# A change to a kernel

A Trainium2 kernel in raw Bass. Each change is traced through the code before it is run; then its result is given, and at the end why.

## The inputs

From the reference program:

~~~python
D_MODEL = 1024
BATCH = 1
SEQ = 128
DEPTH = 2
DEC_BATCH = 1
DEC_SEQ = 512
PAST_LEN = 128
GRID_W = 64
N_EVEN = (DEPTH + 1) // 2
N_ODD = DEPTH // 2
N_MOD = 6
RMS_EPS = 1e-6
ROPE_THETA = 10000.0
NEG_INF = -1e30
Q_BLOCK = 128
CONV_DIM = 512
CONV_W = 3
HEAD_DIM_B = 64
N_HEADS_B = 8
N_KV_B = 2
WINDOW = 128
BAND_BLOCK = 128
EVEN_IN = 3 * CONV_DIM + (N_HEADS_B + 2 * N_KV_B) * HEAD_DIM_B
EVEN_OUT = CONV_DIM + N_HEADS_B * HEAD_DIM_B
N_HEADS_C = 8
Q_LORA = 384
KV_LORA = 256
NOPE_C = 64
ROPE_C = 32
V_DIM_C = 64
MLA_SCALE = (NOPE_C + ROPE_C) ** -0.5
CHUNK = 128
N_GROUPS_D = 4
GROUP_DIM_D = 128
D_D = N_GROUPS_D * GROUP_DIM_D
ODD_IN = Q_LORA + KV_LORA + ROPE_C + 2 * D_D
ODD_OUT = N_HEADS_C * V_DIM_C + D_D
PEER_HEADS = 8
PEER_DK = 256
N_KEYS = 128
N_EXPERTS = N_KEYS * N_KEYS
PEER_TOPK = 16
PEER_BLOCK = 128
kernel_name = "hybrid_diffusion_prefix_step"
~~~

The reference program's inputs, by name, type and shape:

~~~text
x_prompt: float32 [1, 128, 1024]
x_sample: float32 [1, 512, 1024]
cache_attn_k: float32 [1, 1, 128, 2, 64]
cache_attn_v: float32 [1, 1, 128, 2, 64]
cache_mla_ckv: float32 [1, 1, 128, 256]
cache_mla_krope: float32 [1, 1, 128, 32]
c: float32 [1, 1024]
c_ctx: float32 [1024]
w_mod: float32 [2, 1024, 6144]
b_mod: float32 [2, 6144]
g_norm1: float32 [2, 1024]
g_norm2: float32 [2, 1024]
ev_w_in: float32 [1, 1024, 2304]
ev_conv_w: float32 [1, 3, 512]
ev_sink: float32 [1, 8]
ev_w_out: float32 [1, 1024, 1024]
od_w_in: float32 [1, 1024, 1696]
od_g_qnorm: float32 [1, 384]
od_w_uq: float32 [1, 384, 768]
od_g_kvnorm: float32 [1, 256]
od_w_ukv: float32 [1, 256, 1024]
od_g_sgu: float32 [1, 512]
od_w_spatial: float32 [1, 4, 128, 128]
od_b_spatial: float32 [1, 4, 128]
od_w_out: float32 [1, 1024, 1024]
peer_wq: float32 [2, 1024, 2048]
peer_subkeys: float32 [2, 8, 2, 128, 128]
peer_u: float32 [2, 16384, 1024]
peer_v: float32 [2, 16384, 1024]
g_final: float32 [1024]
~~~

## The kernel

This version passes the check below. Parts that the changes do not touch are left out, as marked.

~~~python
import concourse.bass as bass
from concourse import mybir
from contextlib import ExitStack
P = 128
D, KD = 1024, 8
NP_TOK, NL_TOK = 128, 512
T, NT = 640, 5
HALF = 320
NKEY, PICKS = 128, 128
NH = 8
EPS = 1e-6
SCALE_B, SCALE_C = 64.0 ** -0.5, 96.0 ** -0.5
SPLIT, FOUND = 8, 8
GROUP = 4
NEG = -1.0e30
def plan():
    chunks, products = [], []
    def add(layer, kind, n, made=1, size=1024, together=False):
# ... lines 19 to 40 left out
def slots():
    slot, before, loads, had = [], [], [], {}
    start = {l: next(n for n, c in enumerate(CHUNKS) if c[:2] == (l, "u")) for l in range(2)}
    for n, chunk in enumerate(CHUNKS):
        w = (n - start[chunk[0]]) % SPLIT
        last, count = had.get(w, (None, 0))
# ... lines 47 to 56 left out
def build(nc, a):
    F, R, U32, BF = mybir.dt.float32, mybir.dt.float32r, mybir.dt.uint32, mybir.dt.bfloat16
    ALU, ACT, AX = mybir.AluOpType, mybir.ActivationFunctionType, mybir.AxisListType
    ctx = ExitStack()
    with ctx:
# ... lines 62 to 64 left out
        end = [base]
        def at(name, shape, off, dt=F):
            return nc.alloc_sbuf_tensor_at(name, shape, dt, offset=off)
        def sb(name, shape, dt=F):
# ... lines 69 to 73 left out
            off = end[0]
            end[0] += (size + 31) // 32 * 32
            return at(name, shape, off, dt)
        def sem(name):
            return ctx.enter_context(nc.semaphore(name))
        SPOTS = NKEY * P * NL_TOK
        BY_DVE = 10
        FIRST_MOD = 16
        x = sb("x", [P, KD, T])
        act_at = end[0]
# ... lines 84 to 87 left out
        w_lo = at("w_lo", [P, SPLIT, 1024], end[0] - SPLIT * 4096, R)
        ident = sb("ident", [P, P])
        ones = sb("ones", [P, P])
        iota = sb("iota", [P, P])
        iota_b = sb("iota_b", [P, P], BF)
        mask_at = end[0]
        mask = sb("mask", [P, 384])
        perm = sb("perm", [P, P])
        rope_at = end[0]
        rope = sb("rope", [P, 2, NL_TOK])
# ... lines 98 to 102 left out
        sink = sb("sink", [P, NH])
# ... lines 104 to 106 left out
        ss = sb("ss", [P, 8])
        c_cols = sb("c_cols", [P, KD, 2])
        tok = sb("tok", [P, 1])
# ... lines 110 to 115 stand in the diff
        a_out = sb("a_out", [P, 2, T])
        work = end[0]
        room = base + slab_bytes - work
# ... lines 119 to 127 left out
        vv = at("vv", [P, NT, 512], work + 20480)
# ... lines 129 to 131 left out
        ckv_old = at("ckv_old", [P, 2, P], work + 45568)
        kr = at("kr", [32, T], work + 46592)
        kr_rope = at("kr_rope", [32, 2, NL_TOK], work + 49152)
# ... lines 135 to 141 stand in the diff
        ckv_hi = at("ckv_hi", [P, 2, 768], act_at + 15360, R)
        ckv_lo = at("ckv_lo", [P, 2, 768], act_at + 21504, R)
        k_head = at("k_head", [96, 2, 768], act_at + 27648)
        q_head = at("q_head", [96, 2, T], act_at + 33792)
        c_all = at("c_all", [P, 2, D], work + 54272)
        w_mod = at("w_mod", [P, BY_DVE, D], act_at)
# ... lines 148 to 151 left out
        w_mod_v = [at(f"w_mod_v{i}", [P, D], act_at + 32768 + 4096 * i) for i in range(2)]
        w_mod_u = at("w_mod_u", [P, 4, D], work + 16384)
        unread_u = at("unread_u", [P, 2, D], work + 32768)
        unread = at("unread", [P, D], a_out_at)
        scores = at("scores", [P, NT, 16, NKEY], work)
        subk = at("subk", [P, 16, NKEY], work + 40960)
        cand = at("cand", [P, NH, 16, 16], work + 40960)
# ... lines 159 to 164 stand in the diff
        part_f = at("part_f", [P, NH, 16], work + 53760)
        gate_v = at("gate_v", [P, NT - 1, PICKS], work + 8192)
# ... lines 167 to 173 stand in the diff
        p_los = at("p_los", [P, SPLIT, NL_TOK], act_at + 16384, R)
        found = at("found", [P, FOUND, D], work + 16384)
        total = at("total", [P, D], a_out_at)
        unread_v = at("unread_v", [P, D], tmp_at)
        where = at("where", [P, 2, PICKS], work + 45056)
        where_i = at("where_i", [P, 2, PICKS], rope_at, U32)
        pick_act = at("pick_act", [P, PICKS], rope_at + 1024)
        part_now = at("part_now", [P, 8], rope_at + 1536)
        p_out = [at("p_out0", [P, 512], mask_at), at("p_out1", [P, 512], rope_at + 2048)]
        l_out = [at(f"l_out{i}", [P, NL_TOK], a_out_at + 2048 * i) for i in range(2)]
# ... lines 184 to 188 left out
        aux = [ctx.enter_context(nc.psum_tensor(f"aux{i}", [P, 2, 512], F)) for i in range(2)]
        const_in = sem("const_in")
        const1_in, cache_in, cache1_in = sem("const1_in"), sem("cache_in"), sem("cache1_in")
# ... lines 192 to 202 left out
        mod_v_in = [sem(f"mod_v_in{i}") for i in range(2)]
# ... lines 204 to 208 left out
        h_ready, hi_ready, lo_ready = sem("h_ready"), sem("hi_ready"), sem("lo_ready")
        rope_done, rope_applied = sem("rope_done"), sem("rope_applied")
        s_done, s_read = sem("s_done"), sem("s_read")
# ... lines 212 to 218 stand in the diff
        subk_in = sem("subk_in")
        shifted, exp_done, picks_ready = sem("shifted"), sem("exp_done"), sem("picks_ready")
        zero_ready, zero_out = sem("zero_ready"), [sem(f"zero_out{l}") for l in range(2)]
# ... lines 222 to 235 left out
        MODS_U = 16
        MODS_AT = 14 * SPLIT
        MODS_LATE = 8
        MODS_B, MODS_D, MODS_C = range(16, 26), range(26, 32), range(32, 40)
# ... lines 240 to 249 stand in the diff
        UM = {l: product_at(l, "u") for l in range(2)}
        IN = {l: product_at(l, "in") for l in range(2)}
        DZV = product_at(1, "dzv")
# ... lines 253 to 257 left out
        NUNIT = NT * NH
        OCTETS = PICKS // 8
        FOURS = NKEY // GROUP
        V_BANKS = [(b, h) for b in ("aux1", "aux0", "acc0", "acc1") for h in range(2)]
        ADDS = [("latent", k) for k in range(4)] + [("prompt", k) for k in range(4)] + \
               [(side, k) for k in range(4, KD) for side in ("latent", "prompt")]
# ... lines 264 to 272 left out
        def s_bank(u):
            return aux[0][:, u % 2, :]
# ... lines 275 to 281 left out
        def wait(eng, s, value):
            if not isinstance(value, int) or value > 0:
# ... lines 284 to 288 left out
        def input_by_both(l, c):
            return SPLIT_BOTH * l + c - LATE + 1
        def value_by_both(l, c):
            return SPLIT_BOTH * l + NKEY - LATE + c + 1
        def last_use(n):
# ... lines 294 to 296 left out
            if kind == "u":
                return made_p, NKEY // GROUP * layer + i // GROUP + 1
            return made, past
        def v_bank(dt):
            name, h = V_BANKS[dt]
            return {"aux1": aux[1], "aux0": aux[0], "acc0": acc[0], "acc1": acc[1]}[name][:, h, :]
# ... lines 303 to 320 left out
        def _(sp):
            def load_chunk(n):
                if BEFORE[n] is not None:
                    sp.wait_ge(*last_use(BEFORE[n]))
                sp.dma_start(landing(SLOT[n], CHUNKS[n][3]), source(n)).then_inc(raw_in[SLOT[n]], 16)
            for n in range(2):
                load_chunk(n)
            for n in range(BY_DVE):
                if n < FIRST_MOD - BY_DVE:
                    sp.dma_start(w_mod0[:, n], a["w_mod0"][n]).then_inc(mod_in[BY_DVE + n], 16)
                sp.dma_start(w_mod[:, n], a["w_mod"][0, n]).then_inc(mod_in[n], 16)
            def used(tile):
                return tile + 1 - (FIRST_MOD - BY_DVE)
            for l in range(2):
                for n in range(0 if l else 1, len(CHUNKS)):
                    if CHUNKS[n][0] == l and CHUNKS[n][1] not in ("u", "v"):
                        if n >= 2:
                            load_chunk(n)
                        if l == 0 and n in B_BESIDE:
                            for k in MODS_B[2 * (n - 1):2 * n]:
                                if n > 1:
                                    sp.wait_ge(mod_used, used(k - 2))
                                sp.dma_start(w_mod_b[:, k % 2], a["w_mod"][0, k]).then_inc(mod_b_in[k % 2], 16)
                        if l == 0 and n in D_BESIDE:
                            i = D_BESIDE.index(n)
                            if i == 0:
                                sp.wait_ge(lo_ready, KD)
                            if i >= 2:
                                sp.wait_ge(mod_used, used(MODS_D[i - 2]))
                            sp.dma_start(w_mod_d[i % 2][:], a["w_mod"][0, MODS_D[i]]).then_inc(mod_d_in[i % 2], 16)
                        if l == 0 and n in C_BESIDE:
                            for i in range(*C_BESIDE[n]):
                                if i == 0:
                                    sp.wait_ge(pv_done, NUNIT)
                                    sp.wait_ge(conv_ready, 4)
                                    sp.wait_ge(state_out, 32)
                                if i >= 3:
                                    sp.wait_ge(mod_used, used(MODS_C[i - 3]))
                                sp.dma_start(w_mod_c[:, i % 3], a["w_mod"][0, MODS_C[i]]).then_inc(mod_c_in[i % 3], 16)
                def load_inputs(i, u):
                    if isinstance(i, int) and i == 0:
                        sp.wait_ge(*last_use(BEFORE[UC[l] + u]))
                    else:
                        sp.wait_ge(made_p, FOURS * l + u // GROUP - 1 + 2 * i)
                    sp.dma_start(landing(u), a["u"][l, bass.ds(u + SPLIT * i, 1)].rearrange("o p n -> (o p) n"))\
                      .then_inc(raw_in[u], 16)
                def load_modulation(t):
                    if t >= 4:
                        sp.wait_ge(mod_u_used, t - 3)
                    rows = a["w_mod"][0, 40 + t] if t < MODS_LATE else a["w_mod"][1, t - MODS_LATE]
                    sp.dma_start(w_mod_u[:, t % 4, :], rows).then_inc(mod_u_in[t % 4], 16)
                for u in range(SPLIT):
                    load_inputs(0, u)
                with sp.Fori(1, MODS_AT // SPLIT if l == 0 else BODIES) as i:
                    for u in range(SPLIT):
                        load_inputs(i, u)
                if l == 0:
                    sp.wait_ge(shifted, NT)
# ... lines 379 to 383 left out
                    for t in range(NKEY - MODS_AT + 4, MODS_LATE + MODS_U):
                        load_modulation(t)
                def load_values(c, u):
                    slot = u
                    sp.dma_start(landing(slot), a["v"][l, bass.ds(c, 1)].rearrange("o p n -> (o p) n"))\
                      .then_inc(raw_in[slot], 16)
                def load_ag(c, u):
                    if not (isinstance(c, int) and c < 4):
                        sp.wait_ge(p_lo, NKEY * l + c - 3)
                    for w, rows in enumerate((a["act_s"][l, bass.ds(c, 1), :, P:T], gate_rows[l][bass.ds(c, 1)])):
                        sp.dma_start(ag[:, u % 4, w], rows.rearrange("o p n -> (o p) n")).then_inc(ag_in[u % 4], 16)
                for u in range(GROUP):
                    sp.wait_ge(*last_use(BEFORE[VC[l] + u]))
                    load_values(u, u)
                for t in range(NT - 1):
                    sp.wait_ge(spots_out[t], 16 * PICKS * (l + 1))
                for s in range(2):
                    sp.wait_ge(a_st[s], 16 * (A_ALL[s] * l + SPLIT // 2))
                for u in range(GROUP):
                    load_ag(u, u)
                for u in range(GROUP, SPLIT):
                    sp.wait_ge(*last_use(BEFORE[VC[l] + u]))
# ... lines 406 to 416 stand in the diff
                        sp.wait_ge(v_done, NKEY * l - SPLIT + u + 1 + SPLIT * i)
                        load_values(u + SPLIT * i, u)
                        if l == 0 and u in (0, 4):
                            sp.wait_ge(mod_v_used, 2 * i + u // 4 - 1)
                            sp.dma_start(w_mod_v[u // 4][:], a["w_mod"][1, bass.ds(MODS_U + u // 4 + 2 * i, 1)]
                                         .rearrange("o p n -> (o p) n")).then_inc(mod_v_in[u // 4], 16)
            for k in range(KD):
                sp.wait_ge(y_ready, k + 1)
                sp.dma_start(a["y"][:, k, :], y[:, k, :]).then_inc(y_out, 16)
            sp.wait_ge(y_out, 16 * KD)
            sp.wait_ge(state_out, 16 * 4)
        @block.gpsimd
        def _(pool):
# ... lines 430 to 438 left out
            def split_loop(l):
                first = UC[l]
                with pool.Fori(0, LATE // SPLIT) as i:
# ... lines 442 to 482 left out
            for l in range(2):
                if l:
                    pool.wait_ge(mod_v_used, 48 - MODS_U)
# ... lines 486 to 495 left out
        def _(pe):
# ... lines 497 to 660 left out
            def out_and_route(l):
# ... lines 662 to 665 left out
                def keys(i):
# ... lines 667 to 670 left out
                    if n >= 2:
                        pe.wait_ge(sc_read, n - 1)
# ... lines 673 to 682 left out
            def experts(l):
# ... lines 684 to 703 left out
                def four_chunks(c, i, far, split, split_value):
                    for j in range(GROUP + 1):
                        if j < GROUP:
# ... lines 707 to 709 left out
                        else:
                            steps = prompt_steps(c // GROUP + far // GROUP * i, c % SPLIT, c // GROUP % 2)
                        for _ in steps:
# ... lines 713 to 717 left out
                def early(i):
                    for c in (0, GROUP):
                        four_chunks(c, i, SPLIT, lo_done, by_pool)
                def late(i):
                    for c in (LATE, LATE + GROUP):
# ... lines 723 to 726 left out
                with pe.Fori(1, LATE // SPLIT) as i:
                    early(i)
                with pe.Fori(0, (NKEY - LATE) // SPLIT) as i:
# ... lines 730 to 739 left out
                def values(i, first=False, past=SPLIT):
                    for u in range(past):
                        chunk_ready(i, u)
                        for dt in range(KD):
                            if first and u == 0 and dt == 0:
                                pe.wait_ge(sc_read, 16 * (l + 1))
# ... lines 746 to 752 left out
                values(0, first=True)
                with pe.Fori(1, BODIES - 1) as i:
                    values(i)
                values(BODIES - 1, past=GROUP)
                for u in range(GROUP, SPLIT):
                    chunk_ready(BODIES - 1, u)
                for dt in range(KD):
                    for u in range(GROUP, SPLIT):
# ... lines 761 to 786 left out
            pe.wait_ge(const1_in, 16 * N_CONST1)
            for t in range(NT):
                pe.wait_ge(vv_ready, t + 1)
# ... lines 790 to 798 stand in the diff
            pe.matmul(aux[1][0:32, 1, :], perm[0:32, 96:128], kr[:, NP_TOK:T],
                      start=True, stop=True).then_inc(rope_done, 1)
            pe.wait_ge(lat_lo, 5)
# ... lines 802 to 805 left out
            flat0 = [b[:].rearrange("p a n -> p (a n)") for b in (aux[0], acc[0])]
            flat1 = aux[1][:].rearrange("p a n -> p (a n)")
            def head_product(h, which):
# ... lines 809 to 816 left out
                for half in range(2):
                    mm = linear(acc[1][0:width, half, 0:cols], w, width, kt, hi, lo,
                                slice(half * cols, (half + 1) * cols), off)
                mm.then_inc(made, 1)
            def head_turn(h):
                has_taken(pe, HEAD + 2 * h)
                pe.matmul(acc[1][0:96, 0, :], perm[0:96, 0:96], q_head[:, h % 2, NP_TOK:T],
# ... lines 824 to 844 left out
            for v in range(NUNIT):
                h, b = divmod(v, NT)
                if h + 1 < NH:
# ... lines 848 to 872 left out
        def _(act):
            act.dma_start(c_cols[:], a["c_cols"]).then_inc(c_cols_in, 16)
            act.dma_start(c_all[:], a["c_all"]).then_inc(c_in, 16)
            act.dma_start(ones[:], a["ones"]).then_inc(ones_in, 16)
# ... lines 877 to 881 left out
            for dst, name in ((b_mod, "b_mod"), (g_norm, "g_norm"), (ident, "ident"), (iota, "iota"),
                              (mask, "mask"), (perm, "perm0"), (rope, "rope0"),
                              (sink, "sink"), (conv_w, "conv_w"), (g_small, "g_small")):
                act.dma_start(dst[:], a[name]).then_inc(const_in, 16)
# ... lines 886 to 902 left out
            def high(n):
                l, row = n // 2, (0, 3)[n % 2]
                for k in range(KD):
                    act.wait_ge(h_ready, KD * n + k + 1)
                    for c, cols in ((0, slice(0, P)), (1, slice(P, T))):
                        h = tmp[:, k % 2, cols]
# ... lines 909 to 911 left out
                    act.activation(a_hi[:, k, :], tmp[:, k % 2, :], ACT.Copy).then_inc(hi_ready, 1)
# ... lines 913 to 945 left out
            def store_zeros(l, n):
                if n == 0:
                    act.wait_ge(zero_ready, l + 1)
                keys = slice(NKEY // ZEROS * n, NKEY // ZEROS * (n + 1))
                act.dma_start(gate_rows[l][keys].rearrange("e p t -> p e t"),
                              zeros[l][:].unsqueeze(1).to_broadcast([P, NKEY // ZEROS, NL_TOK]))\
                   .then_inc(zero_out[l], 16)
            for u in range(NUNIT + 4):
                if u % 2 == 0 and u // 2 < ZEROS:
                    store_zeros(0, u // 2)
                if 3 <= u < NUNIT + 3:
# ... lines 957 to 961 left out
                    act.activation(pt_sb[:, v % 2, 0:n], aux[1][:, 0, 0:n], ACT.Copy).then_inc(pt_ready, 1)
                if u >= 4:
                    v = u - 4
                    j, s, b = UNITS0[v]
                    rows = slice(64 * s, 64 * s + 64)
                    act.wait_ge(pv_done, v + 1)
                    act.activation(y[rows, 4 + j, b * P:(b + 1) * P], aux[1][rows, 1, 0:P], ACT.Copy)\
                       .then_inc(pv_read, 1)
                if conv_done(u - 3) is not None:
# ... lines 971 to 978 left out
                if u in MIXED_AT:
                    k = MIXED_AT.index(u)
# ... lines 981 to 985 left out
            def out_and_route(l):
                act.wait_ge(pv_read, NUNIT * (l + 1))
                act.dma_start(subk[:], a["subk"][l]).then_inc(subk_in, 16)
# ... lines 989 to 995 stand in the diff
                if l == 0:
                    act.wait_ge(mod_used, MODS_D.stop - (FIRST_MOD - BY_DVE))
# ... lines 998 to 1001 left out
                for i in range(16):
# ... lines 1003 to 1005 left out
                    take(m, halves(tmp[:, i % 2, :]), feature(m))
            def experts(l):
# ... lines 1008 to 1015 left out
                def prompt(g, k):
                    act.wait_ge(made_p, FOURS * l + g + 1)
                    if not (isinstance(g, int) and g < 2 and l == 0):
# ... lines 1019 to 1025 left out
                def group(g, i, splits):
                    for j in range(GROUP):
                        c = GROUP * g + j
                        m0 = UM[l] + c
                        activation(c % 2, m0, m0 + 1 + SPLIT * i, A_ALL[c % 2] * l + c // 2 + 4 * i,
                                   m0 // 2 + 1 + 4 * i, SPLIT * i + c)
                        if splits:
                            for k in ((), (0,), (1,), (2, 3))[j]:
                                high_u(GROUP * (g + 1) + k, i)
                    prompt(g + 2 * i, g % 2)
                def exponentials(n):
                    act.wait_ge(shifted, NT * l + n + 1)
                    gate_in = picks[:, 2, ROUTED[n], :]
                    act.activation(gate_in, gate_in, ACT.Exp).then_inc(exp_done, 1)
                def bodies(first, past):
# ... lines 1041 to 1051 stand in the diff
                group(30, 0, True)
                def high_v(i, u):
                    slot = u
                    act.wait_ge(raw_in[slot], 16 * LOADS[VC[l] + u] + 16 * i)
                    act.activation(w_hi[:, slot, :], landing(slot), ACT.Copy).then_inc(hi_v, 1)
                def high_p(i, u):
                    n = NKEY * l + u + SPLIT * i
                    act.wait_ge(p_made, n + 1)
                    if isinstance(i, int) and i == 0:
# ... lines 1061 to 1064 left out
                for c in range(NKEY - GROUP, NKEY):
# ... lines 1066 to 1080 left out
                        high_v(i, u)
            out_and_route(0)
            experts(0)
# ... lines 1084 to 1091 stand in the diff
            high(2)
            for i in range(3):
                m, n = DZV + i, min(2, NT - 2 * i)
                take(m, vv[:, 2 * i:2 * i + n, :], acc[m % 2][:, 0:n, :], ACT.Gelu_apprx_tanh)
# ... lines 1096 to 1098 left out
            for t in range(NT):
                if t:
                    act.wait_ge(ss_ready, t)
                act.activation(rstd[:, 0:512], vv[:, t, :], ACT.Square, accum_out=ss[:, t:t + 1])\
# ... lines 1103 to 1147 left out
            flat0 = [b[:].rearrange("p a n -> p (a n)") for b in (aux[0], acc[0])]
            flat1 = aux[1][:].rearrange("p a n -> p (a n)")
# ... lines 1150 to 1156 left out
            for u in range(NUNIT + 2):
                if u >= 2:
# ... lines 1159 to 1161 left out
                    rows = slice(64 * (h % 2), 64 * (h % 2) + 64)
                    if h + 1 < NH and b in (0, 2):
# ... lines 1164 to 1184 left out
        def _(dve):
            steps = [0]
            def note(ins):
                ins.then_inc(dve_step, 1)
                steps[0] += 1
            def settle():
                dve.wait_ge(dve_step, steps[0])
            def step(ins):
                note(ins)
                settle()
# ... lines 1195 to 1202 left out
            def add_square(k):
# ... lines 1204 to 1207 left out
                dve.tensor_tensor(rstd[:], rstd[:], tmp[:, q % 2, :], ALU.add).then_inc(sq_used, 1)
# ... lines 1209 to 1219 left out
            def add_to_x(k, l, row, banks, free):
                parts = [(slice(0, P), banks[0][:, 0:P], 0), (slice(P, HALF), banks[0][:, P:HALF], 1),
                         (slice(HALF, T), banks[1][:, 0:HALF], 1)]
                for i, (cols, src, c) in enumerate(parts):
                    ins = dve.scalar_tensor_tensor(x[:, k, cols], src, mod[:, l, KD * row + k, c:c + 1],
# ... lines 1225 to 1282 left out
            def conv_in(j):
# ... lines 1284 to 1289 left out
                note(dve.tensor_tensor(u_pad[:, 1:129], bank[:, 0, 0:P], gate_c[:, 0:P], ALU.mult))
                note(dve.tensor_tensor(u_pad[:, 131:323], bank[:, 0, P:HALF], gate_c[:, P:HALF], ALU.mult))
# ... lines 1292 to 1299 left out
            def conv_out(j):
                has_taken(dve, IN[0] + 6 + 3 * j)
                note(dve.tensor_tensor(y[:, j, 0:P], y[:, j, 0:P], conv[:, 0:P], ALU.mult))
# ... lines 1303 to 1307 left out
            for u in range(NUNIT + 3):
                if u - 2 in MIXED_AT:
                    low_part(MIXED_AT.index(u - 2), 1)
# ... lines 1311 to 1318 left out
                if u < NUNIT:
# ... lines 1320 to 1325 left out
                    if b > 0:
                        note(ins)
                        skip = P * (local(b)[0] - b)
                        ins = dve.scalar_tensor_tensor(s_sb[:, u % 4, P:n], s_bank(u)[:, P:n], SCALE_B,
# ... lines 1330 to 1332 left out
                    step(dve.reduce_max(st[:, 0:1], s_sb[:, u % 4, 0:n], AX.X))
                    dve.tensor_scalar(st[:, 1:2], st[:, 0:1], sink[:, hd:hd + 1], -1.0, ALU.max, ALU.mult)\
                       .then_inc(neg_ready, 1)
                for after, piece in enumerate((conv_in, conv_sum, conv_out)):
                    c = conv_done(u - 4 - after)
                    if c is not None and c % 3 == 2:
                        piece(c // 3)
                if u in D_AT:
                    i = D_AT.index(u)
                    modulate_next(MODS_D[i], w_mod_d[i % 2][:], mod_d_in[i % 2], i // 2 + 1)
            def out_and_route(l):
# ... lines 1344 to 1367 left out
                for i in range(16):
                    n = 16 * l + i
                    dve.wait_ge(sc_done, n + 1)
# ... lines 1371 to 1377 stand in the diff
                    for h in range(heads):
                        note(dve.max(values[:, h, r], data(h)))
                    settle()
                    spend()
                    for h in range(heads):
                        note(dve.max_index(indices[:, h, r], values[:, h, r], data(h)))
                    settle()
                    spend()
                    if half == 0:
                        for h in range(heads):
                            note(dve.match_replace(data(h), values[:, h, r], data(h), NEG))
                        settle()
                        spend()
            def low_u(l, c):
                dve.wait_ge(hi_v, input_by_both(l, c))
                dve.tensor_tensor(w_lo[:, c % SPLIT, :], landing(c % SPLIT), w_hi[:, c % SPLIT, :].bitcast(F),
# ... lines 1394 to 1400 stand in the diff
                        lows[0] += 1
                def spend(us):
                    if spent[0] is not None:
# ... lines 1404 to 1420 stand in the diff
                        step(dve.tensor_tensor(cand[:], part_f[:].unsqueeze(3).to_broadcast(four),
                                               iota[:, 0:16].unsqueeze(1).unsqueeze(1).to_broadcast(four),
                                               ALU.is_equal))
                        spend(3.1)
                        step(dve.tensor_tensor(cand[:], cand[:],
                                               side[1][:, :, s, :].unsqueeze(2).to_broadcast(four), ALU.mult))
                        step(dve.tensor_reduce(picks[:, s, t, :].rearrange("p (h k) -> p h k", h=NH), cand[:],
                                               AX.X, ALU.add))
                        spend(4.6)
                    gate = picks[:, 2, t, :].rearrange("p (h k) -> p h k", h=NH)
# ... lines 1431 to 1439 stand in the diff
                    step(dve.tensor_reduce(sums, every, AX.X, ALU.add))
                    step(dve.reciprocal(sums, sums))
                    step(dve.tensor_tensor(every, every, sums.unsqueeze(2).to_broadcast([P, NH, 16]), ALU.mult))
                def place_gates(t):
                    share(t)
                    expert, gate, total = some[:], picks[:, 2, t, :], gate_v[:, t - 1, :]
                    note(dve.tensor_copy(total, gate))
                    note(dve.memset(repeated[:], 0.0))
                    step(dve.scalar_tensor_tensor(expert, picks[:, 1, t, :], float(P), picks[:, 0, t, :],
                                                  ALU.mult, ALU.add))
                    spend(1.5)
                    for h in range(1, NH):
# ... lines 1452 to 1466 stand in the diff
                    step(dve.tensor_scalar(aside[:], iota[:], asides[:, t - 1:t], None, ALU.add))
                    step(dve.tensor_tensor(aside[:], aside[:], spot[:], ALU.subtract))
                    step(dve.tensor_tensor(aside[:], aside[:], repeated[:], ALU.mult))
                    step(dve.tensor_tensor(spot[:], spot[:], aside[:], ALU.add))
                    dve.tensor_copy(spot_i[:, t - 1, :], spot[:]).then_inc(spots_ready, 1)
# ... lines 1472 to 1482 stand in the diff
                place_gates(4)
                share(0)
# ... lines 1485 to 1493 left out
                for c in range(lows[0], NKEY):
# ... lines 1495 to 1497 left out
                if l == 0:
                    for t in range(NKEY - MODS_AT, MODS_LATE + MODS_U):
                        modulate_u(t)
                    dve.wait_ge(mod_u_used, MODS_LATE + MODS_U)
# ... lines 1502 to 1508 left out
            def experts(l):
# ... lines 1510 to 1519 left out
                def modulate_v(i, s):
                    dve.wait_ge(mod_v_in[s], 16 + 16 * i)
                    for c in range(2):
                        wait(dve, mod_v_sum, 2 * s + c + 4 * i)
                        dve.tensor_tensor_reduce(out=unread_v[:], in0=w_mod_v[s][:], in1=c_all[:, c, :], scale=1.0,
                                                 scalar=0.0, op0=ALU.mult, op1=ALU.add,
                                                 accum_out=mod_v[:, s, c:c + 1]).then_inc(mod_v_sum, 1)
                    dve.wait_ge(mod_v_sum, 2 * s + 2 + 4 * i)
                    dve.tensor_copy(mod[:, 1, bass.ds(MODS_U + s + 2 * i, 1), :], mod_v[:, s:s + 1, :])\
                       .then_inc(mod_v_used, 1)
# ... lines 1530 to 1534 left out
                def parts(q, half):
                    dve.wait_ge(act_in[half], 64 * (OCTETS * l + 1) + 64 * q)
                    cols = slice(4 * half, 4 * half + 4)
                    dve.tensor_tensor(part_now[:, cols], pick_act[:, bass.ds(8 * q + 4 * half, 4)],
                                      picks[:, 2, 0, bass.ds(8 * q + 4 * half, 4)], ALU.mult)\
                       .then_inc(part_ready, 1)
                    dve.wait_ge(part_ready, 2 * OCTETS * l + half + 1 + 2 * q)
                def add_row(q, half, j, first=False):
                    k = PICKS * l + 4 * half + j + SPLIT * q
                    u = 4 * half + j
# ... lines 1545 to 1548 left out
                           .then_inc(added, 1)
                    else:
                        dve.scalar_tensor_tensor(total[:], found[:, u, :], part_now[:, u:u + 1], total[:],
# ... lines 1552 to 1559 stand in the diff
                        add_row(q, half, u % 4, first and u % 4 == 0)
                    low_p(i, u)
                    if not (isinstance(i, int) and i == 0):
# ... lines 1563 to 1567 left out
                def body(i):
                    for u in range(SPLIT):
                        half = (u // 4 + 1) % 2
                        chunk(i, u, i - 1 if half else i, half)
# ... lines 1572 to 1582 left out
                for n, (side, k) in enumerate(ADDS):
                    if side == "latent":
# ... lines 1585 to 1588 left out
                        cols, src, c = slice(P, T), v_bank(k), 1
                    else:
                        dve.wait_ge(total_turned, l + 1)
                        cols, src, c = slice(0, P), v_bank(k // 4)[:, k % 4 * P:(k % 4 + 1) * P], 0
                    dve.scalar_tensor_tensor(x[:, k, cols], src, mod[:, l, 40 + k, c:c + 1], x[:, k, cols],
                                             ALU.mult, ALU.add).then_inc(v_taken, 1)
                    if side == "prompt" and k >= 2:
                        add_square(k - 1)
                dve.wait_ge(v_taken, 16 * (l + 1))
                if l == 0:
                    dve.wait_ge(mod_v_used, 48 - MODS_U)
# ... lines 1600 to 1610 left out
            dve.wait_ge(const1_in, 16 * N_CONST1)
            for t in range(NT):
                dve.scalar_tensor_tensor(vv[:, t, :], vv[:, t, :], ss[:, t:t + 1], g_sgu[:], ALU.mult, ALU.mult)\
                   .then_inc(vv_ready, 1)
# ... lines 1615 to 1618 left out
                                             ALU.mult, ALU.mult).then_inc(lat_norm, 1)
                dve.wait_ge(lat_norm, first + tiles)
            for c in range(2):
# ... lines 1622 to 1630 stand in the diff
                    [(t[:, k, 0:P], slice(0, P)), (ckv_old[:, k, :], slice(P, 2 * P)),
                     (t[:, k, P:T], slice(2 * P, 768))]
                for src, cols in parts:
                    ins = dve.tensor_tensor(lo[:, k, cols], src, hi[:, k, cols].bitcast(F), ALU.subtract)
                    if cols.stop < parts[-1][1].stop:
                        note(ins)
                ins.then_inc(lat_lo, 1)
            dve.wait_ge(cache1_in, 16 * 4)
            rotate(5, kr[:, NP_TOK:T], aux[1][0:32, 1, :], kr_rope, 32)
            for i in range(2):
                note(dve.tensor_copy(k_head[64:96, i, 0:P], kr[:, 0:P]))
                ins = dve.tensor_copy(k_head[64:96, i, 2 * P:768], kr[:, P:T])
                if i == 0:
                    note(ins)
            ins.then_inc(kr_ready, 1)
            flat0 = [b[:].rearrange("p a n -> p (a n)") for b in (aux[0], acc[0])]
            def turn_head(h):
                rotate(6 + h, q_head[:, h % 2, NP_TOK:T], acc[1][0:96, 0, :], rope[0:96], 96)
            turn_head(0)
            for u in range(NUNIT + 2):
                if u >= 2:
# ... lines 1652 to 1658 left out
                    if h + 1 < NH and b == 1:
                        turn_head(h + 1)
                if u < NUNIT:
                    n, st = (P if u % NT == 0 else T), stat[:, u % 2, :]
                    dve.wait_ge(s_done, NUNIT + u + 1)
                    step(dve.reduce_max(st[:, 0:1], flat0[u % 2][:, 0:n], AX.X))
# ... lines 1665 to 1672 left out
def constants():
    import numpy as np
    f = np.float32
    out = {"ident": np.eye(P, dtype=f), "ones": np.ones((P, P), f),
           "iota": np.tile(np.arange(NKEY, dtype=f), (P, 1))}
    q, k = np.arange(P)[:, None], np.arange(3 * P)[None, :]
    out["mask"] = np.where(np.abs(k - P - q) <= P, 0.0, NEG).astype(f)
# ... lines 1680 to 1693 left out
    rope1, perm1 = np.zeros((P, 2, NL_TOK), f), np.zeros((P, P), f)
    rope1[0:64, 0] = 1.0
    rope1[64:96, 0], rope1[64:96, 1] = cos, sin
    perm1[64:96, 64:96] = swap(32)
    perm1[0:32, 96:128] = swap(32)
    out["rope1"], out["perm1"] = rope1, perm1
    out["rope_k"] = np.stack([cos, sin], axis=1)
    return {n: np.ascontiguousarray(v, dtype=f) for n, v in out.items()}
def layout(i):
# ... lines 1703 to 1713 left out
    o["w_mod"] = i["w_mod"].transpose(0, 2, 1).reshape(2, 48, P, D)
    o["w_mod0"] = chunks(i["w_mod"][0][:, 10 * P:16 * P])
# ... lines 1716 to 1751 left out
def kernel(**inputs):
# ... lines 1753 to 1759 left out
    data = layout({n: _np.asarray(v) for n, v in inputs.items()})
# ... lines 1761 to 1777 left out
~~~

## The check

Each version is built for the chip and then run in the instruction-level simulator with its race detector on. The run must end, and the outputs must be finite and agree with the reference within bounds. A version can fail by a data race, a semaphore race, a deadlock, NaN or inf, wrong values, a read of memory that it has not written, or a refusal by the build. The simulator fills memory that was never written with NaN and refuses most reads of bytes that still belong to an earlier tile.

## Change 1, to the kernel above

~~~diff
--- before.py
+++ after.py
@@ -110,6 +110,7 @@
         tokens, asides = sb("tokens", [P, NT - 1]), sb("asides", [P, NT - 1])
         tmp_at = end[0]
         tmp = sb("tmp", [P, 2, T])
+        rstd_at = end[0]
         rstd = sb("rstd", [P, T])
         picks = at("picks", [P, 3, NT, PICKS], tmp_at)
         a_out_at = end[0]
@@ -135,7 +136,7 @@
         p_sb = at("p_sb", [P, 2, T], work + 46592)
         pt1 = at("pt1", [P, T], work + 51712)
         ws_t = at("ws_t", [P, 4, P], work)
-        b_s = at("b_s", [1, 4, P], work + 2048)
+        b_s = at("b_s", [P, 4, P], work + 2048)
         g_sgu = at("g_sgu", [P, 512], work + 4096)
         cq_hi = at("cq_hi", [P, 3, T], act_at, R)
         cq_lo = at("cq_lo", [P, 3, T], act_at + 7680, R)
@@ -159,6 +160,9 @@
         top_v = at("top_v", [P, 16, 16], work + 49152)
         top_i = at("top_i", [P, 16, 16], work + 50176, U32)
         top_f = at("top_f", [P, 16, 16], work + 51200)
+        tops = {1: (top_v, top_i), 2: (at("top_v2", [P, 16, 16], rstd_at), at("top_i2", [P, 16, 16], rstd_at + 1024, U32)),
+                3: (at("top_v3", [P, 16, 16], rope_at), at("top_i3", [P, 16, 16], rope_at + 1024, U32))}
+        cand_1 = at("cand_1", [P, 16, 16], rope_at + 2048)
         best = at("best", [P, NH, 16], work + 52224)
         place = at("place", [P, NH, 16], work + 52736, U32)
         part_i = at("part_i", [P, NH, 16], work + 53248, U32)
@@ -167,7 +171,7 @@
         spot_i = at("spot_i", [P, NT - 1, PICKS], work + 10240, U32)
         spot, repeated = at("spot", [P, PICKS], work + 49152), at("repeated", [P, PICKS], work + 49664)
         aside, some = at("aside", [P, PICKS], work + 50176), at("some", [P, PICKS], work + 50688)
-        same, same_g = at("same", [P, 16 * 112], work + 40960), at("same_g", [P, 16 * 112], work + 16384)
+        same = at("same", [P, 16 * 112], work + 40960)
         zeros = [at(f"zeros{l}", [P, NL_TOK], work + (34368, 54272)[l]) for l in range(2)]
         ag = at("ag", [P, 4, 2, NL_TOK], work)
         p_his = at("p_his", [P, SPLIT, NL_TOK], act_at, R)
@@ -212,7 +216,7 @@
         neg_ready, e_ready, p_ready = sem("neg_ready"), sem("e_ready"), sem("p_ready")
         pt_done, pt_ready, pv_done, pv_read = sem("pt_done"), sem("pt_ready"), sem("pv_done"), sem("pv_read")
         state_out = sem("state_out")
-        mix_done, mix_read, vv_ready = sem("mix_done"), sem("mix_read"), sem("vv_ready")
+        mix_done, mix_read, vv_ready, gated = sem("mix_done"), sem("mix_read"), sem("vv_ready"), sem("gated")
         conv_ready, ss_ready, ss_inv, ss_root = sem("conv_ready"), sem("ss_ready"), sem("ss_inv"), sem("ss_root")
         lat_norm, lat_hi, lat_lo, kr_ready = sem("lat_norm"), sem("lat_hi"), sem("lat_lo"), sem("kr_ready")
         sc_done, sc_read = sem("sc_done"), sem("sc_read")
@@ -240,10 +244,10 @@
         B_BESIDE, D_BESIDE = range(1, 6), (8, 9, 11, 12, 14, 16)
         C_BESIDE = {25: (0, 5), 26: (5, 6), 27: (6, 7), 28: (7, 8)}
         D_AT = (4, 10, 12, 19, 21, 28)
-        LATE = 24
+        LATE = 16
         SPLIT_BOTH = NKEY - LATE + NKEY
         ROUTED = (1, 2, 3, 4, 0)
-        EXP_AT = (12, 24, 40, 56, 72)
+        EXP_AT = (4, 24, 48, 64, 80)
         ZEROS = 16
         OUT = {l: product_at(l, "out") for l in range(2)}
         WQ = {l: product_at(l, "wq") for l in range(2)}
@@ -406,11 +410,11 @@
                     load_values(u, u)
                 for s in range(2):
                     sp.wait_ge(a_st[s], 16 * A_ALL[s] * (l + 1))
-                if l == 0:
-                    for u in range(2):
-                        sp.dma_start(w_mod_v[u][:], a["w_mod"][1, MODS_U + u]).then_inc(mod_v_in[u], 16)
                 for u in range(GROUP, SPLIT):
                     load_ag(u, u)
+                    if l == 0 and u < GROUP + 2:
+                        sp.dma_start(w_mod_v[u - GROUP][:], a["w_mod"][1, MODS_U + u - GROUP])\
+                          .then_inc(mod_v_in[u - GROUP], 16)
                 with sp.Fori(1, BODIES) as i:
                     for u in range(SPLIT):
                         load_ag(u + SPLIT * i, u)
@@ -790,9 +794,8 @@
                 if t >= 2:
                     pe.wait_ge(mix_read, t - 1)
                 for g in range(4):
-                    out = aux[1][:, t % 2, g * P:(g + 1) * P]
-                    pe.matmul(out, vv[:, t, g * P:(g + 1) * P], ws_t[:, g, :], start=True, stop=False)
-                    mm = pe.matmul(out, ones[0:1, :], b_s[:, g, :], start=False, stop=True)
+                    mm = pe.matmul(aux[1][:, t % 2, g * P:(g + 1) * P], vv[:, t, g * P:(g + 1) * P], ws_t[:, g, :],
+                                   start=True, stop=True)
                 mm.then_inc(mix_done, 1)
             pe.wait_ge(mix_read, NT)
             has_taken(pe, IN[1] + 5)
@@ -989,7 +992,7 @@
                 if l == 0:
                     act.wait_ge(conv_ready, 4)
                 else:
-                    act.wait_ge(mix_read, NT)
+                    act.wait_ge(gated, NT)
                 act.wait_ge(made, OUT[l])
                 for k in range(0 if l else KD - 1, KD):
                     act.activation(a_hi[:, k, :], y[:, k, :], ACT.Copy).then_inc(hi_ready, 1)
@@ -1041,11 +1044,11 @@
                     with act.Fori(0, past - first) as i:
                         for g in (2 * first, 2 * first + 1):
                             group(g, i, True)
-                for g in range(3):
+                for g in range(EXP_AT[0] // GROUP):
                     group(g, 0, False)
                 exponentials(0)
-                for g in range(3, 6):
-                    group(g, 0, g == 5)
+                for g in range(EXP_AT[0] // GROUP, EXP_AT[1] // GROUP):
+                    group(g, 0, g + 1 >= LATE // GROUP)
                 for n in range(1, NT):
                     exponentials(n)
                     bodies(EXP_AT[n] // SPLIT, EXP_AT[n + 1] // SPLIT if n < NT - 1 else BODIES - 1)
@@ -1084,8 +1087,9 @@
             def x_complete(l):
                 return lambda k: act.wait_ge(v_taken, 16 * l + ADDS.index(("prompt", k)) + 1)
             squares(x, complete=x_complete(0))
-            for dst, name in ((perm, "perm1"), (rope, "rope1"), (ws_t, "ws_t"), (b_s, "b_s"), (g_sgu, "g_sgu")):
+            for dst, name in ((perm, "perm1"), (rope, "rope1"), (ws_t, "ws_t"), (g_sgu, "g_sgu")):
                 act.dma_start(dst[:], a[name]).then_inc(const1_in, 16)
+            act.dma_start(b_s[:], a["b_s"].to_broadcast([P, 4, P])).then_inc(const1_in, 16)
             root()
             for n in range(4):
                 store_zeros(1, n)
@@ -1371,7 +1375,33 @@
                     note(dve.tensor_copy(scores[:, 0:4, i, :],
                                          aux[n % 2][:, 0, :].rearrange("p (t k) -> p t k", t=4)))
                     dve.tensor_copy(scores[:, 4, i, :], aux[n % 2][:, 1, 0:P]).then_inc(sc_read, 1)
-                dve.wait_ge(sc_read, 16 * (l + 1))
+                    dve.wait_ge(sc_read, n + 1)
+                    first_level(i)
+                    if i % 2:
+                        second_level_1(i // 2)
+            def first_level(i):
+                for half in range(2):
+                    r = slice(8 * half, 8 * half + 8)
+                    for t, (values, _) in tops.items():
+                        note(dve.max(values[:, i, r], scores[:, t, i, :]))
+                    settle()
+                    for t, (values, indices) in tops.items():
+                        note(dve.max_index(indices[:, i, r], values[:, i, r], scores[:, t, i, :]))
+                    settle()
+                    if half == 0:
+                        for t, (values, _) in tops.items():
+                            note(dve.match_replace(scores[:, t, i, :], values[:, i, r], scores[:, t, i, :], NEG))
+                        settle()
+            def second_level_1(h):
+                step(dve.tensor_tensor(cand_1[:], top_v[:, 2 * h, :].unsqueeze(2).to_broadcast([P, 16, 16]),
+                                       top_v[:, 2 * h + 1, :].unsqueeze(1).to_broadcast([P, 16, 16]), ALU.add))
+                pairs = cand_1[:].rearrange("p i j -> p (i j)")
+                for half in range(2):
+                    r = slice(8 * half, 8 * half + 8)
+                    step(dve.max(best[:, h, r], pairs))
+                    step(dve.max_index(place[:, h, r], best[:, h, r], pairs))
+                    if half == 0:
+                        step(dve.match_replace(pairs, best[:, h, r], pairs, NEG))
             def top16(heads, values, indices, data, spend):
                 for half in range(2):
                     r = slice(8 * half, 8 * half + 8)
@@ -1394,7 +1424,7 @@
                                   ALU.subtract).then_inc(lo_v, 1)
             def route(l):
                 four = [P, NH, 16, 16]
-                lows, spent = [LATE], [None]
+                lows, spent, routed = [LATE], [None], [0]
                 def lows_to(past):
                     while lows[0] < past:
                         low_u(l, lows[0])
@@ -1404,17 +1434,22 @@
                         spent[0] += us
                         while spent[0] > 5.3:
                             spent[0] -= 5.3
-                            lows_to(min(lows[0] + 1, NKEY))
+                            with_high = EXP_AT[routed[0]] + GROUP if routed[0] < NT else NKEY
+                            lows_to(min(lows[0] + 1, with_high))
                 def route_tile(t):
-                    def data(h):
-                        return scores[:, t, h, :]
-                    top16(16, top_v, top_i, data, lambda: spend(3.9))
-                    step(dve.tensor_copy(top_f[:], top_i[:]))
-                    side = [v[:].rearrange("p (h s) k -> p h s k", s=2) for v in (top_v, top_f)]
-                    step(dve.tensor_tensor(cand[:], side[0][:, :, 0, :].unsqueeze(3).to_broadcast(four),
-                                           side[0][:, :, 1, :].unsqueeze(2).to_broadcast(four), ALU.add))
-                    spend(2.5)
-                    top16(NH, best, place, lambda h: cand[:, h].rearrange("p i j -> p (i j)"), lambda: spend(3.1))
+                    values, indices = tops.get(t, (top_v, top_i))
+                    if t not in tops:
+                        top16(16, values, indices, lambda h: scores[:, t, h, :], lambda: spend(3.9))
+                    step(dve.tensor_copy(top_f[:], indices[:]))
+                    side = [v[:].rearrange("p (h s) k -> p h s k", s=2) for v in (values, top_f)]
+                    if t != 1:
+                        step(dve.tensor_tensor(cand[:], side[0][:, :, 0, :].unsqueeze(3).to_broadcast(four),
+                                               side[0][:, :, 1, :].unsqueeze(2).to_broadcast(four), ALU.add))
+                        if spent[0] is None:
+                            spent[0] = 0.0
+                        spend(2.5)
+                        top16(NH, best, place, lambda h: cand[:, h].rearrange("p i j -> p (i j)"),
+                              lambda: spend(3.1))
                     for s, (amount, op) in enumerate(((4, ALU.logical_shift_right), (15, ALU.bitwise_and))):
                         step(dve.tensor_scalar(part_i[:], place[:], amount, None, op))
                         step(dve.tensor_copy(part_f[:], part_i[:]))
@@ -1431,9 +1466,10 @@
                     dve.tensor_tensor(gate, best[:], best[:, :, 0:1].to_broadcast([P, NH, 16]),
                                       ALU.subtract).then_inc(shifted, 1)
                     dve.wait_ge(shifted, NT * l + ROUTED.index(t) + 1)
+                    routed[0] += 1
                     spend(0.3)
                 def share(t):
-                    lows_to(EXP_AT[ROUTED.index(t)])
+                    lows_to(EXP_AT[ROUTED.index(t)] + GROUP if t != ROUTED[0] else LATE)
                     dve.wait_ge(exp_done, NT * l + ROUTED.index(t) + 1)
                     every = picks[:, 2, t, :].rearrange("p (h k) -> p h k", h=NH)
                     sums = best[:, :, 0]
@@ -1452,15 +1488,14 @@
                         n = 16 * h
                         k, pairs, cost = slice(n, n + 16), [P, 16, n], 0.28 * h + 0.2
                         eq = same[:, 0:16 * n].rearrange("p (k j) -> p k j", k=16)
-                        eq_g = same_g[:, 0:16 * n].rearrange("p (k j) -> p k j", k=16)
                         step(dve.tensor_tensor(eq, expert[:, k].unsqueeze(2).to_broadcast(pairs),
                                                expert[:, 0:n].unsqueeze(1).to_broadcast(pairs), ALU.is_equal))
                         spend(cost)
-                        note(dve.tensor_tensor(eq_g, eq, gate[:, 0:n].unsqueeze(1).to_broadcast(pairs), ALU.mult))
                         step(dve.tensor_reduce(spot[:, 0:n], eq.rearrange("p k j -> p j k"), AX.X, ALU.max))
+                        step(dve.tensor_tensor(eq, eq, gate[:, 0:n].unsqueeze(1).to_broadcast(pairs), ALU.mult))
                         spend(2 * cost)
                         note(dve.tensor_tensor(repeated[:, 0:n], repeated[:, 0:n], spot[:, 0:n], ALU.max))
-                        step(dve.tensor_reduce(aside[:, 0:16], eq_g, AX.X, ALU.add))
+                        step(dve.tensor_reduce(aside[:, 0:16], eq, AX.X, ALU.add))
                         step(dve.tensor_tensor(total[:, k], total[:, k], aside[:, 0:16], ALU.add))
                         spend(cost + 0.4)
                     note(dve.tensor_scalar(spot[:], expert, float(NL_TOK), tokens[:, t - 1:t], ALU.mult, ALU.add))
@@ -1472,11 +1507,10 @@
                     dve.wait_ge(spots_ready, (NT - 1) * l + t)
                     spend(1.5)
                 route_tile(1)
+                place_gates(1)
                 route_tile(2)
-                place_gates(1)
-                spent[0] = 0.0
+                place_gates(2)
                 route_tile(3)
-                place_gates(2)
                 route_tile(4)
                 place_gates(3)
                 route_tile(0)
@@ -1552,8 +1586,8 @@
                                                  ALU.mult, ALU.add).then_inc(added, 1)
                 def chunk(i, u, q=None, half=0, first=False):
                     form(i, u)
-                    if l == 0 and u in (3, 7):
-                        modulate_v(i, u // 4)
+                    if l == 0 and u in ((6, 7) if isinstance(i, int) and i == 0 else (3, 7)):
+                        modulate_v(i, 1 if u == 7 else 0)
                     if q is not None:
                         if u % 4 == 0:
                             parts(q, half)
@@ -1622,9 +1656,11 @@
                 has_taken(dve, IN[1] + 8 + c)
             for n in range(NT):
                 dve.wait_ge(mix_done, n + 1)
-                part = y[:, 4:8, n * P:(n + 1) * P]
-                dve.tensor_tensor(part, part, aux[1][:, n % 2, :].rearrange("p (g t) -> p g t", g=4), ALU.mult)\
+                part, mixed = y[:, 4:8, n * P:(n + 1) * P], tmp[:, n % 2, 0:512].rearrange("p (g t) -> p g t", g=4)
+                dve.tensor_tensor(mixed, aux[1][:, n % 2, :].rearrange("p (g t) -> p g t", g=4), b_s[:], ALU.add)\
                    .then_inc(mix_read, 1)
+                dve.wait_ge(mix_read, n + 1)
+                dve.tensor_tensor(part, part, mixed, ALU.mult).then_inc(gated, 1)
                 t, hi, lo, k = (cq, cq_hi, cq_lo, n) if n < 3 else (ckv, ckv_hi, ckv_lo, n - 3)
                 dve.wait_ge(lat_hi, n + 1)
                 parts = [(t[:, k, :], slice(0, T))] if n < 3 else \
~~~

### Trace

1. The hunks, in order.
 - `rstd_at`: names the offset of `rstd`.
 - `b_s`: grows from [1,4,P] to [P,4,P] at work+2048.
 - `tops`, `cand_1`: new tables in the bytes of `rstd` and `rope`.
 - `same_g`: removed. Semaphore `gated`: new.
 - `LATE` goes from 24 to 16; `EXP_AT` becomes (4, 24, 48, 64, 80).
 - sp: the first two `w_mod_v` loads now sit among the `load_ag` calls.
 - pe: the bias matmul is dropped, leaving one matmul with start and stop.
 - act: waits on `gated`; exponentials come at other groups; `b_s` is loaded by broadcast.
 - dve scores loop: `first_level` for tiles 1 to 3 and `second_level_1` for tile 1.
 - dve `route`: limits on lows, `routed`, no top16 over `scores` for tiles in `tops`, `place_gates` reordered and `eq` multiplied in place.
 - dve `chunk`: `modulate_v` at u 6 and 7 in the first trip.
 - dve mix: bias added into `tmp`, then the product increments `gated`.

2. `b_s`: [P,4,128] fp32 is 2048 bytes per partition, work+2048 to work+4096, and `g_sgu` begins at work+4096. `ws_t` fills work to work+2048. The sizes meet without overlap. The semaphore still gets five increments of 16 on `const1_in` from this group (four in the loop, one after), as many as before; the dve wait on `16 * N_CONST1` precedes the mix loop. Closed by that wait.

3. Does the bias keep its value? Formerly `ones[0:1, :]` times `b_s[:, g, :]` added row g to every output partition. Now every partition holds the row and `mixed` adds it. One PSUM input (`aux[1]`) and one SBUF input (`b_s`), both starting at partition 0, are legal. The PE refills bank t%2 after `pe.wait_ge(mix_read, t - 1)`, and `mix_read` is incremented by the add that reads the bank, so bank order holds. The product reads `mixed` after `dve.wait_ge(mix_read, n + 1)`. `y` is read by act after `act.wait_ge(gated, NT)`, and the increment now sits on the write of `part`. That closes the mix hunk, apart from who else uses `tmp` at that time: those lines are partly left out.

4. Do the moved modulation loads hang? sp issues `load_ag(4)`, whose wait is `p_lo >= 1`, then `w_mod_v[0]`; `load_ag(5)` waits for 2, then `w_mod_v[1]`. The vector engine now asks for slot 0 at u=6 and slot 1 at u=7, after forming chunks 0 to 5, so the forms that feed those counts come first. In trip 1, sp at u=0 waits `mod_v_used >= 1` and at u=4 for 2, both given in trip 0.

5. `LATE = 16`: PE `early` runs `Fori(1, 2)`, one trip after the unlooped part; `late` runs 14 trips of 8, so 16+112 = 128 chunks. On act, groups 1 to 5 precede `exponentials(1)`; splits hold for g=3,4,5, which do `high_u` of 16–19, 20–23, 24–27. In `share(2)`, `lows_to(24 + 4)` needs highs up to 27: available before act stands at `exponentials(1)`. For n=2, bodies 3 to 5 make highs to 51, and `lows_to(48 + 4)` asks up to 51. `spend` limits lows by `EXP_AT[routed] + GROUP`: with routed=1 this is 28, again inside what act makes without a further exponential. For tile 1, `share` asks only `lows_to(LATE)`, a no-op as `lows` begins at 16, and `exponentials(0)` comes after group 0, which uses pool-split chunks. No cycle shows in the printed lines.

6. `eq` in place: `tensor_reduce(spot...)` reads `eq` under `step` before the multiply overwrites it, and `aside` is reduced from `eq` after that step. The result matches the old order.

7. `rope` bytes: `rope` is 2·512·4 = 4096 bytes. `top_v3` takes 0–1024, `top_i3` 1024–2048, `cand_1` 2048–3072. `cand_1` is last read in `second_level_1`, before experts use `p_out1` at the same offset. `where_i` (0–1024), `pick_act` (1024–1536) and `part_now` share the `top_v3`/`top_i3` bytes, but `part_now` and the row work belong to the values phase, after route. The pool's use of `where_i` stands in lines left out.

8. `rstd` bytes: `tmp` is 2·640·4 = 5120 bytes, a multiple of 32, so `rstd_at` = tmp_at+5120. `rstd` is 2560 bytes. But `picks = at("picks", [P, 3, NT, PICKS], tmp_at)` is 3·5·128·4 = 7680 bytes: exactly `tmp` plus `rstd`. Plane 2 (the gates) starts at 2·5·512 = 5120, i.e. at `rstd_at`. So `picks[:, 2, t, :]` lies at rstd_at + 512t:
 - t=0: 0–512; t=1: 512–1024; t=2: 1024–1536; t=3: 1536–2048.
 `top_v2` is 16·16·4 = 1024 bytes at 0–1024, so its lists 8 to 15 are the bytes of `picks[:, 2, 1, :]`. `top_i2` at 1024–2048 is gates 2 and 3.

9. Is `top_v2` read before the gate of tile 1 is written? `first_level` writes it during the scores loop. Then the order is `route_tile(1)`, `place_gates(1)`, `route_tile(2)`. `route_tile(1)` sets `gate = picks[:, 2, t, :]` with t=1 and writes `dve.tensor_tensor(gate, best[:], ...)`: 128 values over `top_v2[:, 8:16, :]`. Act applies Exp there, and `share(1)` normalises it. Only afterwards does `route_tile(2)` take `values, indices = tops.get(t, ...)` and build `cand` from `values`. Nothing between rewrites `top_v2`; `if t not in tops` skips its top16. So for heads 4 to 7 of tile 2 (lists 8–15) the candidates are sums of tile 1's softmax gates, not of tile 2's key scores.

10. Is it a race instead? Dve waits `shifted`, act's Exp waits `shifted`, and `share(1)` waits `exp_done` before more dve work, so every access is ordered. The values are finite and were written. Indices in `top_i2` are intact at `route_tile(2)` since its own gate write to 1024–1536 comes after `top_f` copied them. Tile 3's tables lie in `rope`, away from `picks`. Picked experts stay in range, so no bounds fault either; only the ranking and softmax weights of 4 heads by 128 latent tokens are wrong, in both layers.

11. Forecast: the overwrite is certain on every schedule, is fully ordered and finite, and changes which experts are chosen and their weights for half the heads of token tile 2. No earlier hang or race appears in the printed lines. Wrong values are the expected first failure; the remaining doubt is whether the bound is loose enough to hide it and whether left-out lines hold something sooner.

Verdict before the run: it gives wrong values (chance of passing: 5 in 100).

### Result

The version read memory that it had not written, or went out of bounds.

~~~text
RuntimeError: Attempt to read data for sbuf tensor top_v2_124 (id: 82) accessed memory that's potentially conflicting with
  - picks_78 (line 67, 
~~~

## Trying a fix

Steps 8 and 9 hold the fault: the read of `top_v2` conflicts with `picks`, whose tile 1 gate owns `top_v2[:, 8:16, :]` before `route_tile(2)` reads it. The message is cut after "(line 67,". The list must be moved before `route_tile(1)`; `scores[:, 2]`, dead after `first_level`, has room.

~~~diff
--- before.py
+++ after.py
@@ -161,7 +161,9 @@
         top_i = at("top_i", [P, 16, 16], work + 50176, U32)
         top_f = at("top_f", [P, 16, 16], work + 51200)
-        tops = {1: (top_v, top_i), 2: (at("top_v2", [P, 16, 16], rstd_at), at("top_i2", [P, 16, 16], rstd_at + 1024, U32)),
+        top_v2 = at("top_v2", [P, 16, 16], rstd_at)
+        tops = {1: (top_v, top_i), 2: (top_v2, at("top_i2", [P, 16, 16], rstd_at + 1024, U32)),
                 3: (at("top_v3", [P, 16, 16], rope_at), at("top_i3", [P, 16, 16], rope_at + 1024, U32))}
         cand_1 = at("cand_1", [P, 16, 16], rope_at + 2048)
+        kept_v2 = at("kept_v2", [P, 16, 16], work + 16384)
         best = at("best", [P, NH, 16], work + 52224)
         place = at("place", [P, NH, 16], work + 52736, U32)
@@ -1439,4 +1441,6 @@
                 def route_tile(t):
                     values, indices = tops.get(t, (top_v, top_i))
+                    if t == 2:
+                        values = kept_v2
                     if t not in tops:
                         top16(16, values, indices, lambda h: scores[:, t, h, :], lambda: spend(3.9))
@@ -1507,4 +1511,5 @@
                     dve.wait_ge(spots_ready, (NT - 1) * l + t)
                     spend(1.5)
+                step(dve.tensor_copy(kept_v2[:], top_v2[:]))
                 route_tile(1)
                 place_gates(1)
~~~

The copy takes all 1024 bytes before the tile 1 gate is written, and `step` orders it. Its target, work+16384 to work+17408, lies in the first rows of `scores[:, 2]`, which nothing reads after the scores loop; `w_mod_u` arrives only after `shifted` reaches NT. `top_i2` is read before gates 2 and 3 overwrite it. The remaining risk is a second fault in the `LATE` schedule, the use of `tmp` in the mix, or another left-out line. Chance of passing: 77 in 100.

The patched version passed the check.

The message names `top_v2` as the refused operand. The pass bears out that its read after the tile 1 gate was the fault, and shows that the check finds no later one; the patched version was not run on a chip. The patch cures the fault and gives up only one added copy per layer. "must be moved" is too strong: other bytes from the start would serve too. That `w_mod_u` comes later rests partly on left-out lines. `top_i2` still depends on gates 2 and 3 coming after its read.

## Why change 1 failed

The rule is that bytes belong to the name that last wrote them, and most reads under an older name are refused. It comes from the check's text and the message; the overlap comes from the code. Before the change each tile filled `top_v` at `work + 49152` and used it up within its own `route_tile`, away from `picks`.

A chip would be harmed too, since the ordered overwrite gives heads 4 to 7 of tile 2 gates in place of scores (not run).

The trace in hindsight. Steps 8 and 9 reach the real cause, and their numbers recount correctly. What misled the forecast is step 10: "The values are finite and were written." The words are true of the bytes, but the step asked only whether they had ever been written, and by an ordered instruction; its "so no bounds fault either" looked only at the range of the picked experts. It did not ask under which name they were last written.

`picks` and `top_v2` are separate names made by `at(...)` over the same bytes, and `picks` wrote last. So the read under `top_v2` stops the run before any output can be compared, and step 11's forecast of wrong values as the first failure inherits the error. Its remark that the overwrite happens on every schedule stands. Step 10 is right that these accesses are no race: the waits on `shifted` and `exp_done` order them.

To carry over. When a change places a new table by hand over existing buffers and keeps it live longer, list every other name on those bytes, including buffers that run past their base tensor as `picks` runs past `tmp`. If another name writes any of the bytes to be read after the table's last write of them and before the read, and waits order that write, this simulator stops at most such reads, so the failure is then an ownership refusal before it is a wrong value.
